# A change to a kernel

A Trainium2 kernel in raw Bass. Each change is traced through the code before it is run; then its result is given, and at the end why.

## The inputs

From the reference program:

~~~python
D_MODEL = 1024
BATCH = 1
SEQ = 512
DEPTH = 2
DEC_BATCH = 1
DEC_SEQ = 32
PAST_LEN = 256
CHUNK = 64
D_MIX = D_MODEL
D_POOL = D_MIX // 4
POOL_WINDOWS = (2, 4, 8, 16)
POOL_GROUP = D_POOL // len(POOL_WINDOWS)
POOL_HIST = max(POOL_WINDOWS) - 1
D_CONF = (D_MIX - D_POOL) // 2
CONF_WIDTH = 31
D_SC = D_MIX - D_POOL - D_CONF
SC_WIDTH = 3
D_IN = D_POOL + 2 * D_CONF + 3 * D_SC
PEER_HEADS = 8
PEER_NKEYS = 128
PEER_EXPERTS = PEER_NKEYS * PEER_NKEYS
PEER_TOPK = 16
PEER_DKEY = 128
PEER_DHALF = PEER_DKEY // 2
PEER_BLOCK = 128
EPS = 1e-6
kernel_name = 'hybrid_pool_conformer_shortconv_peer_step'
_drawn_inputs = setup_inputs
def setup_inputs(seed: int = 0) -> dict:
    key = jax.random.key(seed)
    ks = jax.random.split(key, 24)
    def nrm(k, shape, scale):
        return jax.random.normal(k, shape, jnp.float32) * scale
    return {
        'x_prompt': nrm(ks[0], (BATCH, SEQ, D_MODEL), 1.0),
        'x_sample': nrm(ks[1], (DEC_BATCH, DEC_SEQ, D_MODEL), 1.0),
        'state_pool': nrm(ks[2], (DEPTH, DEC_BATCH, POOL_HIST, D_POOL), 1.0),
        'state_dwconv': nrm(ks[3], (DEPTH, DEC_BATCH, CONF_WIDTH - 1, D_CONF), 0.5),
        'state_shortconv': nrm(ks[4], (DEPTH, DEC_BATCH, SC_WIDTH - 1, D_SC), 1.0),
        'g_mix': 1.0 + nrm(ks[5], (DEPTH, D_MODEL), 0.02),
        'w_in': nrm(ks[6], (DEPTH, D_MODEL, D_IN), D_MODEL ** -0.5),
        'w_pool': nrm(ks[7], (DEPTH, len(POOL_WINDOWS), POOL_GROUP, POOL_GROUP), POOL_GROUP ** -0.5),
        'pool_scale': 1.0 + nrm(ks[8], (DEPTH, D_POOL), 0.02),
        'w_dw': nrm(ks[9], (DEPTH, CONF_WIDTH, D_CONF), CONF_WIDTH ** -0.5),
        'b_dw': nrm(ks[10], (DEPTH, D_CONF), 0.02),
        'ln_g': 1.0 + nrm(ks[11], (DEPTH, D_CONF), 0.02),
        'ln_b': nrm(ks[12], (DEPTH, D_CONF), 0.02),
        'w_sc': nrm(ks[13], (DEPTH, SC_WIDTH, D_SC), SC_WIDTH ** -0.5),
        'w_out': nrm(ks[14], (DEPTH, D_MIX, D_MODEL), D_MIX ** -0.5),
        'g_ffn': 1.0 + nrm(ks[15], (DEPTH, D_MODEL), 0.02),
        'w_q': nrm(ks[16], (DEPTH, D_MODEL, PEER_HEADS * PEER_DKEY), D_MODEL ** -0.5),
        'sub_keys': nrm(ks[17], (DEPTH, PEER_HEADS, 2, PEER_NKEYS, PEER_DHALF), PEER_DHALF ** -0.5),
        'expert_u': nrm(ks[18], (DEPTH, PEER_EXPERTS, D_MODEL), D_MODEL ** -0.5),
        'expert_v': nrm(ks[19], (DEPTH, PEER_EXPERTS, D_MODEL), PEER_HEADS ** -0.5),
        'g_final': 1.0 + nrm(ks[20], (D_MODEL,), 0.02),
    }
def setup_inputs(seed=0):
    import zlib
    import numpy as np
    out = dict(_drawn_inputs(seed))
    spreads = {}
    factors = {'ln_b': 2.804, 'g_final': 2.953}
    for name, (base, spread) in spreads.items():
        noise = np.random.default_rng([zlib.crc32(name.encode()), seed]).standard_normal(out[name].shape)
        drawn = base * np.exp(spread * noise) if base else spread * noise
        out[name] = __import__('jax').numpy.asarray(drawn.astype(out[name].dtype))
    for name, factor in factors.items():
        out[name] = (out[name] * factor).astype(out[name].dtype)
    return out
~~~

## The kernel

This version passes the check below. Parts that the changes do not touch are left out, as marked.

~~~python
import math
from contextlib import ExitStack
import concourse.bass as bass
from concourse import mybir
ALU = mybir.AluOpType
ACT = mybir.ActivationFunctionType
AX = mybir.AxisListType
F32 = mybir.dt.float32
U32 = mybir.dt.uint32
I32 = mybir.dt.int32
P = 128
RING = 13
GROUP = 8
TICKS = 42
# ... lines 15 to 22 left out
QUARTERS = 4
QUARTERED = 2
GELU_AT = ((4, 6, 14, 27), (8, 16, 21, 27))
U_QUARTERS = ([8] * 4 + [16] * 2 + [6, 6, 1, 1, 1, 1, 8, 8] + [2] * 8 + [3, 3, 4, 3, 3],
              [4] * 8 + [2, 2, 2, 2, 8, 8, 4, 4] + [4, 6, 6, 8, 8] + [5, 5, 5, 6, 6, 5])
V_CLOSE = [2, 3, 3, 4, 4, 4] + [4] * 6 + [2] * 3
# ... lines 29 to 34 stand in the diff
V_WEIGHT = [4, 3, 3, 2, 3, 3, 3, 3, 6, 7, 7, 7, 6] + [2] * 11 + [3, 3, 3, 5] + [5] * 11 + [3, 3, 3]
V_ALONE = [2, 2, 2, 2, 3, 3, 3, 3, 7, 8, 7, 7, 5, 2, 3, 2, 3, 2, 4, 2, 2, 2, 2, 2, 6, 6, 2] + [4] * 8 + [2, 0, 4, 4, 2, 2, 2]
V_LATE = [3, 3, 3, 5] + [5] * 10 + [3, 3, 3]
# ... lines 38 to 58 stand in the diff
    SEQ, LS = A["x_prompt"].shape[1], A["x_sample"].shape[1]
    DP, DC, DSC = A["state_pool"].shape[3], A["state_dwconv"].shape[3], A["state_shortconv"].shape[3]
    HP, HC, HS = A["state_pool"].shape[2], A["state_dwconv"].shape[2], A["state_shortconv"].shape[2]
    NE = A["expert_u"].shape[1]
    HEADS, NK, DH = A["sub_keys"].shape[1], A["sub_keys"].shape[3], A["sub_keys"].shape[4]
    TOPK = 16
    KPICK = HEADS * TOPK
    DC8 = D // P
# ... lines 67 to 70 left out
    ITEMS = len(ORDER)
    COPIES = P // LS
    SPICK = KPICK // COPIES
# ... lines 74 to 79 stand in the diff
        return ORDER[m][1] == TILES - 1
    def first_tile(m):
        return ORDER[m][1] == 0
    def width(m):
        return LS if is_sample(m) else P
# ... lines 85 to 89 left out
        return sum(outputs_state(i) for i in range(m + 1))
    def samples(m):
        return sum(is_sample(i) for i in range(m + 1))
# ... lines 93 to 95 left out
        return sum(pairs(i) for i in range(m)) + pair + 1
    def upto(m, part=QUARTERS - 1):
        return QUARTERS + m if m else part + 1
    def weighed(m, part=QUARTERS - 1):
        return QUARTERS * m + part + 1 if m < QUARTERED else (QUARTERS - 1) * QUARTERED + m + 1
    def columns(m, part, quartered):
        return slice(SPICK * part, SPICK * (part + 1)) if m < quartered else slice(0, picks(m))
    def queried(m):
        return m + HEADS // 2
# ... lines 105 to 110 left out
    def share(weight, t0, t1, lo, hi, tick):
        if not t0 <= tick < t1:
            return range(0)
        whole = sum(weight[t0:t1])
        return range(*(lo + math.floor((hi - lo) * sum(weight[t0:t]) / whole + 1e-9) for t in (tick, tick + 1)))
# ... lines 116 to 127 stand in the diff
    def opening():
        first, second = ([key for tick in ticks for key in u_at(0, tick)] for ticks in (range(4), range(4, 6)))
# ... lines 130 to 138 stand in the diff
        engine.wait_ge(s_free[AT[key] % RING], AT[key] // RING + 1)
    def last_u(n):
        return "u", n, picks(n) - 1
    def last_v(v):
        return "v", v, width(v) - 1
# ... lines 144 to 148 left out
    def per_band(v):
        return width(v) // 4
    def bands(v):
# ... lines 152 to 158 stand in the diff
    assert [g for n in range(ITEMS + 1) for tick in range(TICKS) for g in groups_at(n, tick)] == GROUPS
    def ended(n, tick, ago):
        return [n] if QUARTERED <= n < ITEMS and tick == U_END[n] + ago else []
# ... lines 162 to 165 left out
    def sums_at(n, tick):
        return [(i, v) for i, (what, v, _, at) in enumerate(X_PLAN) if at == (n, tick) and what != "norm"]
    def norms_at(n, tick):
# ... lines 169 to 175 stand in the diff
        return moved(X_PLAN.index(next(x for x in X_PLAN if x[0] == "sum" and x[1] == v)) + 1)
    eu = A["expert_u"].rearrange("l e d -> (l e) d")
    ev = A["expert_v"].rearrange("l e d -> (l e) d")
    with ExitStack() as ctx:
        def sb(name, shape, dt=F32):
            return ctx.enter_context(nc.sbuf_tensor(name, shape, dt))
        def ps(name):
            return ctx.enter_context(nc.psum_tensor(name, [P, 1024], F32))
# ... lines 184 to 191 stand in the diff
        x_out = sb("x_out", [P, D])
        hT = sb("hT", [P, DC8, P])
        yT = hT
        xn = hT[:, :, :].rearrange("p c t -> p (c t)")
        work = sb("work", [P, 1440])
# ... lines 197 to 200 left out
        coefT = sb("coefT", [P, 2, P])
        ids = sb("ids", [P, KPICK], U32)
        idsT = sb("idsT", [P, 2, P], U32)
# ... lines 204 to 211 left out
        iota_f = sb("iota_f", [P, TOPK])
# ... lines 213 to 216 left out
        hsum = sb("hsum", [P, HEADS])
        rcnt = sb("rcnt", [P, CP, TOPK])
        eps = sb("eps", [P, 1])
# ... lines 220 to 225 stand in the diff
        FIRST_TAPS = HC + 1 - 8
        PARTS = ((0, 3), (3, 5), (5, 7), (7, 8))
        upper = work[:, 0:1024]
# ... lines 229 to 249 left out
        def laid_off(q):
            turn, o = divmod(LS - 1 + q, LS)
            return strip[:, LS * turn:LS * (turn + HALVES)].rearrange("p (s o) -> p s o", o=LS)[:, :, o]
        laid = laid_off(0)
# ... lines 254 to 259 stand in the diff
        p_conv = tri(psB[:, 0:384])
        p_mean, p_var = psB[:, 0:128], psB[:, 128:256]
        p_ya = tri(psB[:, 512:768])
        q0 = [tri(ps[:, o:o + 256]) for ps in (psB, psH) for o in (0, 512)]
        def scores0(pair, h, half, kept=False):
# ... lines 265 to 309 left out
        s_pC = sem("third_projection_made")
        s_mix = sem("x_projected_out")
        s_qry = sem("queries_made")
        s_sc2 = sem("last_scores_made")
# ... lines 314 to 353 left out
        s_h = sem("h_turned_back")
# ... lines 355 to 363 left out
        s_idsT = sem("turned_ids_ready")
        s_row = [sem(f"row_landed_{j}") for j in range(RING)]
        s_free = [sem(f"row_done_{j}") for j in range(RING)]
# ... lines 367 to 369 left out
        s_cT = sem("turned_coefficients_kept")
        s_strip = sem("coefficients_laid_out")
        s_xo = sem("x_out_loaded")
        s_yend = sem("sums_taken")
# ... lines 374 to 379 stand in the diff
        def rows_of(m):
            k = ORDER[m][1]
            return slice(k * P, k * P + width(m))
# ... lines 383 to 393 left out
        def _(sp):
            def load_params():
                for name, r, n in (("g_mix", 0, DC8), ("g_ffn", DC8, DC8), ("pool_scale", 2 * DC8, CP)):
                    sp.dma_start(rows[r:r + n, 1, 0:DEPTH * P].rearrange("c (l p) -> c l p", l=DEPTH),
                                 A[name].rearrange("l (c p) -> c l p", p=P)).then_inc(s_gn, 16)
                taps = rows[0:NCH, 0, 0:DEPTH * DC].rearrange("r (l c) -> r l c", l=DEPTH)
                for k, e in TAP_LOADS:
                    sp.dma_start(taps[TAP + k:TAP + e, :, :],
                                 A["w_dw"][:, k:e, :].rearrange("l r c -> r l c")).then_inc(s_prm, 16)
                sp.dma_start(taps[STAP:NCH, :, :], A["w_sc"].rearrange("l r c -> r l c")).then_inc(s_prm, 16)
                for name, r in (("b_dw", BIAS), ("ln_g", LNG), ("ln_b", LNB)):
                    sp.dma_start(taps[r:r + 1, :, :],
                                 A[name].rearrange("(a l) c -> a l c", a=1)).then_inc(s_prm, 16)
# ... lines 407 to 411 left out
            def load_w_out(l):
                sp.dma_start(w_out[:, :, :], A["w_out"][l].rearrange("(c p) n -> p c n", p=P)).then_inc(s_wout, 16)
            def load_w_q(l):
                sp.dma_start(w_q[:, :, :], A["w_q"][l].rearrange("(c p) n -> p c n", p=P)).then_inc(s_wq, 16)
# ... lines 416 to 435 left out
            def load_states(m):
                l = layer(m)
                sp.wait_ge(s_idsT, upto(m - 1))
                sp.dma_start(upper[0:HP, 0:DP], A["state_pool"][l, 0]).then_inc(s_hst, 16)
                sp.dma_start(upper[0:HC, DP:DP + DC], A["state_dwconv"][l, 0]).then_inc(s_hst, 16)
                sp.dma_start(upper[0:HS, DP + DC:D], A["state_shortconv"][l, 0]).then_inc(s_hst, 16)
            def store_states(m):
# ... lines 443 to 446 left out
                sp.dma_start(O["new_shortconv_" + o][l, 0], upper[0:HS, DP + DC:D]).then_inc(s_nso, 16)
            def mixer(m, tick):
# ... lines 449 to 452 left out
                if tick == X1:
                    sp.wait_ge(s_x1, m + 1)
                    sp.dma_start(x_mid[rows_of(m), :], xb[0:width(m), :]).then_inc(s_xst, 16)
                if tick == LOAD_X and m + 1 < ITEMS:
                    load_x(m + 1)
                if tick == LOAD_X and m == 0:
                    sp.wait_ge(s_k1, 1)
                    sp.dma_start(keys_1, x_out[:, :]).then_inc(s_k1st, 16)
            def banded(v, dram):
# ... lines 462 to 467 stand in the diff
                    else:
                        sp.wait_ge(s_k1st, 16)
                        sp.wait_ge(s_ids, routed(0, QUARTERS - 1))
                    sp.wait_ge(s_xst, 16 * (v + 1))
                    for chip, dram in banded(v, x_mid[rows_of(v), :]):
# ... lines 473 to 479 stand in the diff
                    sp.wait_ge(s_fin, NORMS.index(v) + 1)
                    k = ORDER[v][1]
# ... lines 482 to 484 left out
                if n == SWITCH:
                    before = sum(layer(m) == 0 for m in range(ITEMS))
                    if tick == SWITCH_W_IN:
                        sp.wait_ge(s_pC, before)
# ... lines 489 to 491 left out
                    if tick == SWITCH_W_OUT:
                        sp.wait_ge(s_mix, before)
                        load_w_out(1)
                    if tick == SWITCH_W_Q:
                        sp.wait_ge(s_qry, queried(before - 1))
                        load_w_q(1)
                        sp.wait_ge(s_sc2, before)
                        sp.wait_ge(s_k1st, 16)
                        sp.dma_start(keys[:, :, :].rearrange("p h n -> p (h n)"), keys_1).then_inc(s_k1ld, 16)
                if (n, tick) == (ITEMS - 1, 1):
                    sp.wait_ge(s_xst, 16 * ITEMS)
                    sp.wait_ge(s_xn2, ITEMS)
                    sp.wait_ge(s_qtT, turned(ITEMS - 1, 1))
# ... lines 505 to 520 left out
            sp.wait_ge(s_nso, 48 * state_count(ITEMS - 1))
            sp.wait_ge(s_xst, 16 * ITEMS)
        @block.gpsimd
        def _(pool):
            halved = [0]
            def add_halves(part, left):
                while left > 1:
                    half = (left + 1) // 2
                    nc.gpsimd.tensor_tensor(part[:, 0:left - half], part[:, 0:left - half], part[:, half:left],
                                            ALU.add).then_inc(s_pp, 1)
# ... lines 531 to 533 left out
            def first_conv():
# ... lines 535 to 538 left out
                nc.gpsimd.tensor_tensor(zc[:, CC - 1, :], prod[:, 0, :], prod[:, 16, :], ALU.add).then_inc(s_c2, 1)
                pool.wait_ge(s_p2, 3)
                add_halves(prod01, HC + 1 - FIRST_TAPS)
                pool.sem_inc(s_c1, 1)
            nc.gpsimd.memset(w_pool[:, :, :], 0.0).then_inc(s_wpz, 1)
            nc.gpsimd.memset(ident[:, :], 0.0).then_inc(s_const, 1)
            nc.gpsimd.iota(iota_i[:, :], pattern=[[1, TOPK]], base=0, channel_multiplier=0).then_inc(s_const, 1)
            pool.wait_ge(s_const, 2)
            nc.gpsimd.affine_select(out=ident[:, :], in_=ident[:, :], compare_op=ALU.not_equal, fill=1.0,
                                    base=0, pattern=[[-1, P]], channel_multiplier=1).then_inc(s_const, 1)
# ... lines 549 to 554 stand in the diff
                    table, index = eu, ids[:, i:i + 1]
                else:
                    if m == 0 and i % LS == 0:
                        pool.wait_ge(s_idsT, upto(0, i // LS))
                    elif i == 0:
                        pool.wait_ge(s_idsT, upto(m))
                    t = index_column(m, i)
                    table, index = ev, idsT[:, m % 2, t:t + 1]
                if at == RING - 1:
                    pool.wait_ge(s_sc2, 1)
                if at >= RING:
                    pool.wait_ge(s_free[j], at // RING)
                nc.gpsimd.indirect_dma_start(out=rows[:, j, :], out_offset=None, in_=table[:, :],
                                             in_offset=bass.IndirectOffsetOnAxis(ap=index, axis=0))\
                    .then_inc(s_row[j], 16)
        @block.scalar
        def _(act):
            steps = [0]
            def step(ins):
                ins.then_inc(act_step, 1)
                steps[0] += 1
            def settle():
                act.wait_ge(act_step, steps[0])
            def rms_std(src, junk, out, n, done):
                step(nc.scalar.activation(junk, src, ACT.Square, accum_out=stat[0:n, out:out + 1]))
                settle()
                nc.scalar.activation(stat[0:n, out + 1:out + 2], stat[0:n, out:out + 1], ACT.Sqrt,
                                     bias=eps[0:n, :], scale=1.0 / D).then_inc(done, 1)
            def norm_rows(m, col, inverted, done):
                act.wait_ge(inverted, m + 1)
                if m and col == 0:
                    act.wait_ge(s_h, m)
                nc.scalar.activation(xn, xb[:, :], ACT.Copy, scale=stat[:, col + 1:col + 2]).then_inc(done, 1)
            def keep_keys():
                act.wait_ge(s_ktT, 1)
                nc.scalar.copy(keys[:, :, :].rearrange("p h n -> p (h n)"), acc[:, :]).then_inc(s_kset, 1)
# ... lines 591 to 593 left out
            def mixer(m, tick):
# ... lines 595 to 647 left out
                if tick == NORM2 and m == 0:
                    act.wait_ge(s_t2, 1)
                    act.sem_inc(s_xn2, 1)
                elif tick == NORM2:
                    norm_rows(m, 2, s_inv2, s_xn2)
                if tick == SCORES:
                    act.wait_ge(s_qry, queried(m))
# ... lines 655 to 657 left out
                    for q in range(2):
                        cols = slice(512 * q, 512 * q + 512)
                        nc.scalar.copy(xb[:, cols], psB[:, cols]).then_inc(s_qt, 1)
# ... lines 661 to 666 left out
            def exponents(m, part):
                act.wait_ge(s_e, upto(m, part))
# ... lines 669 to 674 left out
            def gelu_of(n, part=0):
# ... lines 676 to 678 left out
                    nc.scalar.activation(dots[:, cols], dots[:, cols], ACT.Gelu).then_inc(s_gelu, 1)
                else:
# ... lines 681 to 686 stand in the diff
                nc.scalar.copy(coefT[:, n, LS * part:LS * (part + 1)], coef_turned[n][part]).then_inc(s_cT, 1)
            def keep_scores():
                act.wait_ge(s_sc2, 1)
                act.wait_ge(s_k1st, 16)
                nc.scalar.copy(x_out[:, :], psB[:, :]).then_inc(s_sck, 1)
            def lay_out_quarter(v, g):
                part, g4 = divmod(g, LS // GROUP)
                k = GROUPS.index((v, g))
                act.wait_ge(s_cT, weighed(v, part))
# ... lines 696 to 704 left out
                act.sem_inc(s_strip, 1)
            def lay_out(v, g):
                k = GROUPS.index((v, g))
                act.wait_ge(s_cT, weighed(v))
# ... lines 709 to 711 left out
                if v == QUARTERED and g < 2:
                    for q in range(1, COPIES):
                        step(nc.scalar.copy(laid_off(q)[:, k % 2 * GROUP:(k % 2 + 1) * GROUP], strip[:, 0:GROUP]))
                    settle()
                dst, src = laid[:, k % 2 * GROUP:(k % 2 + 1) * GROUP], coefT[:, v % 2, 0:width(v)]
# ... lines 717 to 726 stand in the diff
            def root_table():
                nc.scalar.activation(junk[:, :], eps[:, :], ACT.Sqrt)
            def first_products():
# ... lines 730 to 733 left out
                for k in range(1, HC + 1):
                    if k == 16:
                        settle()
                        act.sem_inc(s_p2, 1)
# ... lines 738 to 740 left out
                act.sem_inc(s_p2, 1)
# ... lines 742 to 746 left out
                act.sem_inc(s_p2, 1)
            def first_queries():
                for pair in range(HEADS // 2):
                    act.wait_ge(s_qry, pair + 1)
# ... lines 751 to 771 left out
            for n in range(ITEMS + 2):
                for tick in range(TICKS):
# ... lines 774 to 784 left out
                        keep_coefficients(v)
                    for i, v in norms_at(n, tick):
# ... lines 787 to 792 stand in the diff
                        else:
                            lay_out(v, g)
        @block.tensor
        def _(pe):
# ... lines 797 to 811 left out
            def turn_quarter_ids(part):
                pe.wait_ge(s_idf, upto(0, part))
                turn_quarter(ids_turned[part], idf[0], part).then_inc(s_iT, 1)
            def turn_quarter_coefficients(n, part):
                pe.wait_ge(s_coef, weighed(n, part))
                if (n, part) == (0, 1):
                    pe.wait_ge(s_idsT, upto(0, 2))
# ... lines 819 to 857 left out
            def mixer(m, tick):
# ... lines 859 to 1014 left out
                if tick == FINISH:
                    pe.wait_ge(s_idf, upto(m))
# ... lines 1017 to 1022 left out
            def turn_h(n):
                if n:
                    pe.wait_ge(s_cT, weighed(n - 1))
# ... lines 1026 to 1028 left out
                last.then_inc(s_h, 1)
            def turn_coefficients(n):
                pe.wait_ge(s_coef, weighed(n))
                turn_tile(n, psH, coef).then_inc(s_cturn, 1)
            def add_tokens(some):
                for _, v, i in some:
# ... lines 1035 to 1041 stand in the diff
                        pe.wait_ge(s_strip, k + 1)
                    landed(pe, ("v", v, i))
                    a, b = place(v, i)
                    first = (k % 2 * GROUP + i % GROUP + 1) * LS - 1 - (QUARTERS * b if v < QUARTERED else b)
                    start, stop = i < 4, i + 4 >= width(v)
                    for half in (0, 512):
# ... lines 1048 to 1053 stand in the diff
                def gated(part):
                    pe.wait_ge(s_win[part], 16)
                    for k in range(*PARTS[part]):
                        for c in range(CP, DC8):
                            last = nc.tensor.matmul(psB[:, c * P:(c + 1) * P], w_in[:, k, c * P:(c + 1) * P], hT[:, k, :],
                                                    start=k == 0 and c in (CP, 4), stop=k == DC8 - 1,
                                                    skip_group_check=True)
# ... lines 1061 to 1080 left out
            def first_queries():
                pe.wait_ge(s_hT2a, 1)
                pe.wait_ge(s_wq, 16)
                def queries(pair):
                    for k in range(DC8):
                        if k == 4 and pair == 0:
                            pe.wait_ge(s_hT2, 1)
                        for h in (2 * pair, 2 * pair + 1):
                            last = nc.tensor.matmul(q0[pair][:, h % 2, :], w_q[:, k, h * P:(h + 1) * P], hT[:, k, :],
                                                    start=k == 0 and h % 2 == 0, stop=k == DC8 - 1,
                                                    skip_group_check=True)
# ... lines 1092 to 1137 left out
            for n in range(ITEMS + 1):
                for tick in range(TICKS):
# ... lines 1140 to 1148 left out
                            turn_quarter_coefficients(n, part)
                    for v in ended(n, tick, TURN):
# ... lines 1151 to 1156 stand in the diff
                        for _ in mixer(n + 1, tick):
                            if tokens:
                                add_tokens(tokens[:some])
# ... lines 1160 to 1165 left out
        def _(dve):
            steps = [0]
            def step(ins):
                ins.then_inc(dve_step, 1)
                steps[0] += 1
            def settle(back=0):
                if steps[0] > back:
                    dve.wait_ge(dve_step, steps[0] - back)
            def chain(ins):
                step(ins)
                settle()
            def consts():
# ... lines 1178 to 1181 left out
                dve.sem_inc(s_ones, 1)
# ... lines 1183 to 1309 left out
            def top_keys(m, pair):
                q = pair // 2
                src = psA if q else psB
                some = [(h, half) for h in range(2) for half in range(2)]
# ... lines 1314 to 1332 left out
            def experts(m, pair):
# ... lines 1334 to 1357 left out
                if m == 0 or pair == pairs(m) - 1:
                    dve.sem_inc(s_idf, 1)
                chain(nc.vector.tensor_scalar(ids[:, o:o + SPICK], idf[m][:, o:o + SPICK],
                                              float(layer(m) * NE), None, ALU.add))
                dve.sem_inc(s_ids, 1)
            def logits(m, part=0):
                cols = columns(m, part, 1)
                heads = (cols.stop - cols.start) // TOPK
                b3 = best[:, cols].rearrange("p (h k) -> p h k", k=TOPK)
                chain(nc.vector.tensor_copy(hsum[:, 0:heads], b3[:, :, 0]))
                chain(nc.vector.tensor_tensor(b3, b3, hsum[:, 0:heads].unsqueeze(2).to_broadcast([P, heads, TOPK]),
# ... lines 1369 to 1375 stand in the diff
                                              None, ALU.add))
                dve.sem_inc(s_idsT, 1)
            def turned_quarter(part):
                dve.wait_ge(s_iT, upto(0, part))
                chain(nc.vector.tensor_scalar(idsT[:, 0, LS * part:LS * (part + 1)], ids_turned[part],
                                              float(layer(0) * NE), None, ALU.add))
                dve.sem_inc(s_idsT, 1)
            def softmax(m, part=0):
# ... lines 1384 to 1387 left out
                dve.wait_ge(s_exp, upto(m, part))
                if m:
                    dve.wait_ge(s_cturn, weighed(m - 1))
# ... lines 1391 to 1425 left out
            def mixer(m, tick):
# ... lines 1427 to 1498 left out
                elif tick == X1:
                    dve.wait_ge(s_mix, m + 1)
                    nc.vector.tensor_tensor(xb[:, :], psA[:, :], xb[:, :], ALU.add).then_inc(s_x1, 1)
# ... lines 1502 to 1504 left out
                if tick == HT2_SET and m == 0:
                    dve.wait_ge(s_t2a, 1)
                    scale_turned(psB, l, DC8, 0, 4).then_inc(s_hT2a, 1)
                    dve.wait_ge(s_t2, 1)
                    scale_turned(psB, l, DC8, 4, DC8).then_inc(s_hT2, 1)
                    dve.wait_ge(s_std2, 1)
                    invert_std(FIRST_STD).then_inc(s_inv2, 1)
                elif tick == HT2_SET:
                    dve.wait_ge(s_t2, m + 1)
                    scale_turned(psB, l, DC8).then_inc(s_hT2, 1)
# ... lines 1515 to 1524 left out
            def weigh(n, part=0):
                cols = columns(n, part, QUARTERED)
                dve.wait_ge(s_gelu, weighed(n, part))
                nc.vector.tensor_tensor(coef[:, cols], dots[:, cols], gates[:, cols], ALU.mult)\
                    .then_inc(s_coef, 1)
            def take_row(n, r):
                j = AT["u", n, r] % RING
                if r == 0:
                    dve.wait_ge(s_h, n + 1)
                landed(dve, ("u", n, r))
                nc.vector.tensor_tensor_reduce(rows[:, j, :], rows[:, j, :], psH[:, :], 1.0, 0.0,
# ... lines 1536 to 1544 stand in the diff
                dve.wait_ge(s_fstd, NORMS.index(v) + 1)
                chain(invert_std(col, n))
                nc.vector.scalar_tensor_tensor(out=x_out[0:n, :], in0=x_out[0:n, :], scalar=stat[0:n, col + 1:col + 2],
                                               in1=xb[0:n, :], op0=ALU.mult, op1=ALU.mult).then_inc(s_fin, 1)
# ... lines 1549 to 1570 left out
            for n in range(ITEMS + 2):
                for tick in range(TICKS):
# ... lines 1573 to 1578 left out
                    picked = u_at(n, tick)
# ... lines 1580 to 1585 left out
                    if n == 0:
                        for _ in first_routing(tick):
                            if picked:
                                take_row(n, picked.pop(0)[2])
                    if n + 1 < ITEMS:
# ... lines 1591 to 1596 stand in the diff
        'pool_scale', 'w_dw', 'b_dw', 'ln_g', 'ln_b', 'w_sc', 'w_out', 'g_ffn', 'w_q', 'sub_keys', 'expert_u',
        'expert_v', 'g_final']
_OUTS = ['y_prompt', 'y_sample', 'new_pool_prompt', 'new_dwconv_prompt', 'new_shortconv_prompt',
         'new_pool_sample', 'new_dwconv_sample', 'new_shortconv_sample']
def kernel(**inputs):
# ... lines 1602 to 1607 left out
    for name in _INS:
        a = _np.ascontiguousarray(inputs[name])
        arrays[f"in_{name}"] = a
        ins[name] = nc.dram_tensor(f"in_{name}", a.shape, _mybir.dt.from_np(a.dtype), kind="ExternalInput").ap()
# ... lines 1612 to 1614 left out
    for _ in range(2):
# ... lines 1616 to 1622 left out
~~~

## The check

Each version is built for the chip and then run in the instruction-level simulator with its race detector on. The run must end, and the outputs must be finite and agree with the reference within bounds. A version can fail by a data race, a semaphore race, a deadlock, NaN or inf, wrong values, a read of memory that it has not written, or a refusal by the build. The simulator fills memory that was never written with NaN and refuses most reads of bytes that still belong to an earlier tile.

## Change 1, to the kernel above

~~~diff
--- before.py
+++ after.py
@@ -29,6 +29,10 @@
 V_QUARTERS = ([0] * 5 + [32, 0, 2, 5, 5, 5, 5, 1, 1, 0, 2, 2, 1, 1, 1, 1, 2, 2, 2, 3, 3, 2] + V_CLOSE,
               [0] * 9 + [6, 6, 6, 2, 2, 2, 2, 0, 2, 1, 2, 1, 2, 2, 2, 3, 3, 2] + V_CLOSE)
 PARKED = 3
+DENSE = (6, 8)
+QUAD = 4
+SPILL_AT, RELOAD_AT = (6, 29), (8, 12)
+S_PLAN = {9: (33, 42, 0, 28), 10: (0, 31, 28, 128)}
 ORDER = [(0, 0), (0, 1), (0, 2), (0, 3), (0, 4), (1, 0), (1, 1), (1, 4), (1, 2), (1, 3)]
 U_WEIGHT = [0, 5, 5, 6, 7, 7, 7, 7] + [0] * 34
 U_LONG = [0, 6, 6, 7, 7, 8, 7, 8, 0, 0, 0, 0, 1, 6, 6] + [5] * 9 + [7, 7] + [0] * 16
@@ -38,21 +42,23 @@
 V_CONV = [1] * 8 + [6] * 4 + [0] * 13 + V_LATE
 V_SHORT = [0.5] * 8 + [6] * 4 + [0] * 13 + V_LATE
 V_LIGHT = [1] * 8 + [4] * 4 + [0.5] * 13 + V_LATE
-V_OWN = {0: V_QUARTERS[0], 1: V_QUARTERS[1], 2: V_CONV, 3: V_LIGHT, 4: V_ALONE, 5: V_SHORT, 6: V_LIGHT, 7: V_ALONE, 8: V_SHORT}
-U_END = [27, 27, 26, 26, 8, 26, 26, 8, 26, 26]
+V_OWN = {0: V_QUARTERS[0], 1: V_QUARTERS[1], 2: V_CONV, 3: V_LIGHT, 4: V_ALONE, 5: V_SHORT, 6: V_LIGHT, 7: V_ALONE, 8: V_SHORT, 9: [1] * 42,
+         10: [2] * 31 + [5] * 11}
+U_END = [27, 27, 26, 26, 8, 26, 26, 8, 26, 32]
+U_OWN = {9: [4] * 32}
+HOT_AT = {9: [2] * 32}
 GELU, WEIGH, TURN = 0, 1, 2
 V_PLAN = {0: [(0, 42, 0, 0, 128)], 1: [(0, 42, 1, 0, 96)],
           2: [(0, 25, 1, 96, 128), (29, 42, 2, 0, 56)],
           3: [(0, 25, 2, 56, 84), (25, 35, 2, 84, 128)], 4: [(0, 36, 3, 0, 128), (37, 42, 4, 0, 14)],
-          5: [(1, 14, 4, 14, 32), (29, 42, 5, 0, 56)],
-          6: [(0, 25, 5, 56, 84), (25, 35, 5, 84, 128)], 7: [(0, 36, 6, 0, 128), (37, 42, 7, 0, 14)],
-          8: [(1, 14, 7, 14, 32), (29, 42, 8, 0, 56)], 9: [(0, 25, 8, 56, 128), (29, 42, 9, 0, 48)],
-          10: [(0, 42, 9, 48, 128)]}
+          5: [(1, 14, 4, 14, 32), (29, 42, 5, 0, 40)],
+          6: [(0, 42, 5, 40, 88)], 7: [(0, 36, 5, 88, 128)],
+          8: [(0, 42, 7, 0, 12)], 9: [(0, 31, 7, 12, 32), (37, 42, 9, 0, 10)],
+          10: [(0, 42, 9, 10, 128)]}
 X_PLAN = [("sum", 0, (0, 36), (1, 2)), ("sum", 1, (2, 10), (2, 27)), ("sum", 2, (3, 10), (3, 36)),
-          ("sum", 3, (4, 10), (4, 36)), ("sum", 4, (5, 8), (5, 15)), ("sum", 5, (6, 10), (6, 36)),
-          ("sum", 6, (7, 10), (7, 36)), ("sum", 7, (8, 8), (8, 15)), ("norm", 5, (9, 2), (9, 4)),
-          ("norm", 6, (9, 8), (9, 10)), ("norm", 7, (9, 14), (9, 16)), ("both", 8, (9, 18), (9, 27)),
-          ("both", 9, (10, 20), (11, 0))]
+          ("sum", 3, (4, 10), (4, 36)), ("sum", 4, (5, 8), (5, 15)), ("sum", 5, (7, 10), (7, 36)),
+          ("sum", 7, (8, 10), (9, 32)), ("norm", 5, (9, 33), (9, 36)), ("norm", 7, (9, 39), (10, 0)),
+          ("both", 6, (10, 20), (11, 0)), ("both", 8, (11, 1), (11, 2)), ("both", 9, (11, 3), (11, 4))]
 SWITCH, SWITCH_W_IN, SWITCH_W_OUT, SWITCH_W_Q = 3, 9, 19, 27
 def build(nc, A, O):
     DEPTH, D = A["g_mix"].shape
@@ -74,6 +80,7 @@
     HALVES = 2 * GROUP
     assert (CP, CC, CS, DC8, KPICK, NK, DH, COPIES, SPICK) == (2, 3, 3, 8, 128, 128, 64, 4, 32)
     assert sorted(ORDER) == [(l, k) for l in range(DEPTH) for k in range(TILES)]
+    GATHERED = [v for v in range(ITEMS) if v not in DENSE]
     def layer(m):
         return ORDER[m][0]
     def is_sample(m):
@@ -116,12 +123,22 @@
     def picks(n):
         return SPICK if is_sample(n) else KPICK
     def u_at(n, tick):
+        if n in U_OWN:
+            return [("u", n, r) for r in share(U_OWN[n], 0, U_END[n], 0, picks(n), tick)]
         if 0 <= n < QUARTERED:
             return [("u", n, r) for r in range(sum(U_QUARTERS[n][:tick]), sum(U_QUARTERS[n][:tick + 1]))]
         return [("u", n, r) for r in share(U_LONG if U_END[n] > 8 else U_WEIGHT, 0, U_END[n], 0, picks(n), tick)] if 0 <= n < ITEMS else []
     def v_at(n, tick):
         weight = V_OWN.get(n, V_WEIGHT)
         return [("v", v, i) for t0, t1, v, lo, hi in V_PLAN.get(n, ()) for i in share(weight, t0, t1, lo, hi, tick)]
+    def s_at(n, tick):
+        if n not in S_PLAN:
+            return []
+        t0, t1, lo, hi = S_PLAN[n]
+        return [("s", DENSE, b) for b in share([1] * TICKS, t0, t1, lo, hi, tick)]
+    def hot_at(n, tick):
+        counts = HOT_AT.get(n, [])
+        return range(sum(counts[:tick]), sum(counts[:tick + 1]))
     def merged(some, others):
         both = [((i + 0.5) / len(part), p, key) for p, part in enumerate((some, others)) for i, key in enumerate(part)]
         return [key for _, _, key in sorted(both)]
@@ -130,9 +147,9 @@
         some = [key for tick in range(6) for key in v_at(0, tick)]
         return first[:-PARKED - 1] + merged(first[-PARKED - 1:], some[:PARKED]) + merged(second, some[PARKED:])
     FETCHES = opening() + [key for n in range(ITEMS + 1) for tick in range(0 if n else 6, TICKS)
-                           for key in v_at(n, tick) + u_at(n, tick)]
+                           for key in merged(s_at(n, tick), v_at(n, tick)) + u_at(n, tick)]
     AT = {key: i for i, key in enumerate(FETCHES)}
-    assert len(AT) == sum(picks(v) + width(v) for v in range(ITEMS))
+    assert len(AT) == sum(picks(v) for v in range(ITEMS)) + sum(width(v) for v in GATHERED) + NK
     def landed(engine, key):
         engine.wait_ge(s_row[AT[key] % RING], 16 * (AT[key] // RING + 1))
     def done(engine, key):
@@ -152,7 +169,7 @@
         return 4 if is_sample(v) else 1
     def spread(v):
         return P if is_sample(v) else width(v)
-    GROUPS = [(v, g) for v in range(ITEMS) for g in range(width(v) // GROUP)]
+    GROUPS = [(v, g) for v in GATHERED for g in range(width(v) // GROUP)]
     def groups_at(n, tick):
         after = v_at(n, tick + 1) if tick + 1 < TICKS else v_at(n + 1, 0)
         return [(v, i // GROUP) for _, v, i in after if i % GROUP == 0]
@@ -169,7 +186,9 @@
         return [(i, v) for i, (what, v, _, at) in enumerate(X_PLAN) if at == (n, tick) and what != "sum"]
     SUMS = [v for what, v, _, _ in X_PLAN if what != "norm"]
     NORMS = [v for what, v, _, _ in X_PLAN if what != "sum"]
-    assert SUMS == list(range(ITEMS))
+    assert sorted(SUMS) == list(range(ITEMS)) and [v for v in SUMS if v in GATHERED] == GATHERED
+    def summed(v):
+        return SUMS.index(v) + 1
     def moved(entries):
         return 16 * sum(bands(X_PLAN[i][1]) for i in range(entries))
     def stored(v):
@@ -184,8 +203,8 @@
         def sem(name):
             return ctx.enter_context(nc.semaphore(name))
         w_in = sb("w_in_sb", [P, DC8, D_IN])
-        w_out = sb("w_out_sb", [P, DC8, D])
-        w_q = sb("w_q_sb", [P, DC8, D])
+        w_oq = sb("w_out_q_sb", [P, 2, DC8, D])
+        w_out, w_q = w_oq[:, 0, :, :], w_oq[:, 1, :, :]
         keys = sb("keys", [P, HEADS, NK])
         rows = sb("rows", [P, RING, D])
         xb = sb("x_mix", [P, D])
@@ -220,6 +239,18 @@
         junk = sb("junk", [P, 1])
         x_mid = nc.dram_tensor("x_mid", [SEQ + LS, D], F32).ap()
         keys_1 = nc.dram_tensor("keys_1", [P, HEADS * NK], F32).ap()
+        kept_coef = nc.dram_tensor("kept_coef", [P, P], F32).ap()
+        kept_ids = nc.dram_tensor("kept_ids", [P, P], U32).ap()
+        w_in_all = w_in[:, :, :].rearrange("p c n -> p (c n)")
+        spread_w = [w_in_all[:, 0:NK * P].rearrange("p (j t) -> p j t", t=P),
+                    w_oq[:, :, :, :].rearrange("p q c n -> p (q c n)").rearrange("p (j t) -> p j t", t=P)]
+        aside = w_in_all[:, NK * P:NK * P + 8 * P].rearrange("p (k t) -> p k t", t=P)
+        sides = [aside[:, 0:2, :], aside[:, 2:4, :]]
+        side_bits = aside[:, 4:6, :].bitcast(U32)
+        coef_back, ids_back = aside[:, 6, :], aside[:, 7, :].bitcast(U32)
+        hot = [buf.rearrange("p c t -> p (c t)").rearrange("p (s q n) -> p s q n", s=2, q=QUAD)
+               for buf in (hT[:, :, :], keys[:, :, :])]
+        count_row = work[:, 1040:1040 + NK]
         NCH = HC + 1 + 3 + HS + 1
         TAP, BIAS, LNG, LNB, STAP = 0, HC + 1, HC + 2, HC + 3, HC + 4
         TAP_LOADS = ((0, 16), (16, 24), (24, 28), (28, HC + 1))
@@ -254,6 +285,8 @@
         psA, psB, psH, acc = ps("psA"), ps("psB"), ps("psH"), ps("acc")
         def tri(ap):
             return ap.rearrange("p (c t) -> p c t", t=P)
+        spread_ps = [tri(ps[:, o:o + 512]) for ps in (psB, psA) for o in (0, 512)]
+        dense_acc = dict(zip(DENSE, (psA, psB)))
         p_u, p_val, p_gate = tri(psB[:, 0:256]), tri(psB[:, 256:640]), tri(psB[:, 640:1024])
         p_sh, p_sb = tri(psA[:, 0:384]), tri(psA[:, 384:768])
         p_sc01, p_sc2 = tri(psA[:, 768:1024]), tri(psB[:, 896:1024])
@@ -374,6 +407,11 @@
         s_fstd = sem("final_std")
         s_fin = sem("final_normed")
         s_xost = sem("x_out_stored")
+        s_spill = sem("first_dense_tile_kept")
+        s_back = sem("first_dense_tile_back")
+        s_hot = sem("one_hots_made")
+        s_spread = sem("weights_spread")
+        s_wide = sem("spread_weights_copied")
         dve_step = sem("dve_step")
         act_step = sem("act_step")
         block = ctx.enter_context(nc.Block())
@@ -462,6 +500,17 @@
                 size = width(v) // bands(v)
                 return [(x_out[q * LS:q * LS + size, :], dram[q * size:(q + 1) * size, :]) for q in range(bands(v))]
             def edges(n, tick):
+                if (n, tick) == SPILL_AT:
+                    a = DENSE[0]
+                    sp.wait_ge(s_idsT, upto(a))
+                    sp.wait_ge(s_cT, weighed(a))
+                    sp.dma_start(kept_coef, coefT[:, a % 2, :]).then_inc(s_spill, 16)
+                    sp.dma_start(kept_ids, idsT[:, a % 2, :]).then_inc(s_spill, 16)
+                if (n, tick) == RELOAD_AT:
+                    sp.wait_ge(s_pC, ITEMS)
+                    sp.wait_ge(s_spill, 32)
+                    sp.dma_start(coef_back, kept_coef).then_inc(s_back, 16)
+                    sp.dma_start(ids_back, kept_ids).then_inc(s_back, 16)
                 for i, v in loads_at(n, tick):
                     if i:
                         sp.wait_ge(s_xost, moved(i))
@@ -473,7 +522,7 @@
                         sp.dma_start(chip, dram).then_inc(s_xo, 16)
                 for i, v in sums_at(n, tick):
                     if X_PLAN[i][0] == "sum":
-                        sp.wait_ge(s_yend, v + 1)
+                        sp.wait_ge(s_yend, summed(v))
                         for chip, dram in banded(v, x_mid[rows_of(v), :]):
                             sp.dma_start(dram, chip).then_inc(s_xost, 16)
                 for i, v in norms_at(n, tick):
@@ -549,6 +598,12 @@
             first_conv()
             for at, (kind, m, i) in enumerate(FETCHES):
                 j = at % RING
+                if kind == "s":
+                    pool.wait_ge(s_free[j], at // RING)
+                    nc.gpsimd.dma_start(out=rows[:, j, :],
+                                        in_=A["expert_v"][layer(m[0])].rearrange("(i n) d -> i n d", n=NK)[:, i, :])\
+                        .then_inc(s_row[j], 16)
+                    continue
                 if kind == "u":
                     if i % SPICK == 0:
                         pool.wait_ge(s_ids, routed(m, i // SPICK))
@@ -681,6 +736,8 @@
                     nc.scalar.activation(dots[:, cols], dots[:, cols], ACT.Gelu, scale=first_scale).then_inc(s_gelu, 1)
             def keep_coefficients(n):
                 act.wait_ge(s_cturn, weighed(n))
+                if n == DENSE[0] + 2:
+                    act.wait_ge(s_spill, 32)
                 nc.scalar.copy(coefT[:, n % 2, 0:width(n)], psH[:, 0:width(n)]).then_inc(s_cT, 1)
             def keep_quarter(n, part):
                 act.wait_ge(s_cturn, weighed(n, part))
@@ -717,10 +774,20 @@
                 dst = dst.rearrange("p (b a) -> p b a", a=4)
                 src = src.rearrange("p (a b) -> p b a", a=4)[:, g * GROUP // 4:(g + 1) * GROUP // 4, :]
                 nc.scalar.copy(dst, src).then_inc(s_strip, 1)
+            def keep_spread(k):
+                x, q = divmod(k, P // QUAD)
+                if k == 0:
+                    act.wait_ge(s_pC, ITEMS)
+                if q == 0 and x:
+                    act.wait_ge(s_mix, ITEMS)
+                    act.wait_ge(s_qry, queried(ITEMS - 1))
+                act.wait_ge(s_spread, k + 1)
+                nc.scalar.copy(spread_w[x][:, :, QUAD * q:QUAD * (q + 1)].rearrange("p j t -> p t j"), spread_ps[k % 4])\
+                    .then_inc(s_wide, 1)
             def final_std(i, v):
                 n = spread(v)
                 if X_PLAN[i][0] == "both":
-                    act.wait_ge(s_yend, v + 1)
+                    act.wait_ge(s_yend, summed(v))
                 else:
                     act.wait_ge(s_xo, moved(i + 1))
                 rms_std(x_out[0:n, :], work[0:n, 0:D], final_column(v), n, s_fstd)
@@ -787,6 +854,8 @@
                         final_std(i, v)
                     if n + 1 < ITEMS:
                         mixer(n + 1, tick)
+                    for k in hot_at(n, tick):
+                        keep_spread(k)
                     for v, g in groups_at(n, tick):
                         if v < QUARTERED:
                             lay_out_quarter(v, g)
@@ -1035,7 +1104,7 @@
                     at = AT["v", v, i]
                     k = GROUPS.index((v, i // GROUP))
                     if i == 0 and v:
-                        pe.wait_ge(s_yend, v)
+                        pe.wait_ge(s_yend, summed(GATHERED[GATHERED.index(v) - 1]))
                     if i == 0 and v == 0:
                         pe.wait_ge(s_idsT, upto(0, 1))
                     if i % GROUP == 0:
@@ -1048,6 +1117,29 @@
                         last = nc.tensor.matmul(acc[LS * a:LS * (a + 1), half:half + 512], strip[:, first:first + LS],
                                                 rows[:, at % RING, half:half + 512], start=start, stop=stop,
                                                 skip_group_check=True)
+                    last.then_inc(s_free[at % RING], 1)
+            def spread_weights(k):
+                if k == 0:
+                    pe.wait_ge(s_idsT, upto(ITEMS - 1))
+                if k >= 4:
+                    pe.wait_ge(s_wide, k - 3)
+                pe.wait_ge(s_hot, k + 1)
+                for q in range(QUAD):
+                    last = nc.tensor.matmul(spread_ps[k % 4][:, q, :], hot[k % 2][:, 0, q, :], hot[k % 2][:, 1, q, :],
+                                            start=True, stop=True)
+                last.then_inc(s_spread, 1)
+            def add_experts(some):
+                for key in some:
+                    _, _, b = key
+                    at = AT[key]
+                    if b == 0:
+                        pe.wait_ge(s_wide, len(DENSE) * P // QUAD)
+                    landed(pe, key)
+                    for x, v in enumerate(DENSE):
+                        for half in (0, 512):
+                            last = nc.tensor.matmul(dense_acc[v][:, half:half + 512], spread_w[x][:, b, :],
+                                                    rows[:, at % RING, half:half + 512],
+                                                    start=b == 0, stop=b == NK - 1, skip_group_check=True)
                     last.then_inc(s_free[at % RING], 1)
             def first_projection():
                 pe.wait_ge(s_hT, 1)
@@ -1151,6 +1243,9 @@
                         turn_coefficients(v)
                     if tick == TURN_H and n + 1 < ITEMS:
                         turn_h(n + 1)
+                    for k in hot_at(n, tick):
+                        spread_weights(k)
+                    add_experts(s_at(n, tick))
                     tokens = v_at(n, tick)
                     some = 8 if (n, tick) == (0, 5) else 4
                     if n + 1 < ITEMS:
@@ -1369,7 +1464,9 @@
                                               ALU.subtract))
                 dve.sem_inc(s_e, 1)
             def turned_ids(m):
-                if m >= 2:
+                if m - 2 == DENSE[0]:
+                    dve.wait_ge(s_spill, 32)
+                elif m >= 2:
                     done(dve, last_v(m - 2))
                 dve.wait_ge(s_iT, upto(m))
                 chain(nc.vector.tensor_scalar(idsT[:, m % 2, 0:width(m)], psA[:, 0:width(m)], float(layer(m) * NE),
@@ -1536,9 +1633,47 @@
                                                ALU.mult, ALU.add, dots[:, r:r + 1]).then_inc(s_free[j], 1)
             def take_sums(i, v):
                 n = spread(v)
-                done(dve, last_v(v))
+                if v in DENSE:
+                    done(dve, ("s", DENSE, NK - 1))
+                else:
+                    done(dve, last_v(v))
                 dve.wait_ge(s_xo, moved(i + 1))
-                nc.vector.tensor_tensor(x_out[0:n, :], acc[0:n, :], x_out[0:n, :], ALU.add).then_inc(s_yend, 1)
+                nc.vector.tensor_tensor(x_out[0:n, :], (dense_acc[v] if v in DENSE else acc)[0:n, :], x_out[0:n, :], ALU.add).then_inc(s_yend, 1)
+            def hot_sides(x):
+                ids_t = ids_back if x == 0 else idsT[:, DENSE[1] % 2, :]
+                if x == 0:
+                    dve.wait_ge(s_back, 32)
+                    dve.wait_ge(s_h, ITEMS)
+                    dve.wait_ge(s_sc2, ITEMS)
+                    chain(nc.vector.scalar_tensor_tensor(
+                        out=count_row.rearrange("p (a b) -> p a b", b=TOPK),
+                        in0=iota_f[:, 0:NK // TOPK].unsqueeze(2).to_broadcast([P, NK // TOPK, TOPK]),
+                        scalar=float(TOPK), in1=iota_f[:, 0:TOPK].unsqueeze(1).to_broadcast([P, NK // TOPK, TOPK]),
+                        op0=ALU.mult, op1=ALU.add))
+                step(nc.vector.tensor_scalar(side_bits[:, 0, :], ids_t, 7, NK - 1,
+                                             ALU.logical_shift_right, ALU.bitwise_and))
+                step(nc.vector.tensor_scalar(side_bits[:, 1, :], ids_t, NK - 1, None, ALU.bitwise_and))
+                settle()
+                chain(nc.vector.tensor_copy(sides[x], side_bits))
+            def one_hots(k):
+                x, q = divmod(k, P // QUAD)
+                if q == 0:
+                    hot_sides(x)
+                    if x:
+                        dve.wait_ge(s_cT, weighed(DENSE[1]))
+                if k >= 2:
+                    dve.wait_ge(s_spread, k - 1)
+                coef_t = coef_back if x == 0 else coefT[:, DENSE[1] % 2, :]
+                t = QUAD * q
+                step(nc.vector.tensor_tensor(hot[k % 2][:, 0, :, :],
+                                             count_row.unsqueeze(1).to_broadcast([P, QUAD, NK]),
+                                             sides[x][:, 0, t:t + QUAD].unsqueeze(2).to_broadcast([P, QUAD, NK]),
+                                             ALU.is_equal))
+                for i in range(QUAD):
+                    step(nc.vector.tensor_scalar(hot[k % 2][:, 1, i, :], count_row, sides[x][:, 1, t + i:t + i + 1],
+                                                 coef_t[:, t + i:t + i + 1], ALU.is_equal, ALU.mult))
+                settle()
+                dve.sem_inc(s_hot, 1)
             def final_norm(v):
                 n, col = spread(v), final_column(v)
                 dve.wait_ge(s_gfin, 16)
@@ -1591,6 +1726,11 @@
                         for _ in mixer(n + 1, tick):
                             if picked:
                                 take_row(n, picked.pop(0)[2])
+                    for k in hot_at(n, tick):
+                        one_hots(k)
+                        for _ in range(2):
+                            if picked:
+                                take_row(n, picked.pop(0)[2])
                     for _, _, r in picked:
                         take_row(n, r)
 _INS = ['x_prompt', 'x_sample', 'state_pool', 'state_dwconv', 'state_shortconv', 'g_mix', 'w_in', 'w_pool',
~~~

### Trace

1. Diff, in order.
 - Constants: DENSE (6, 8), QUAD 4, SPILL_AT/RELOAD_AT, S_PLAN; V_OWN, U_END[9]=32, U_OWN, HOT_AT; new V_PLAN and X_PLAN.
 - GATHERED; `u_at`, `s_at`, `hot_at`, FETCHES, its assert, GROUPS, SUMS, `summed`.
 - SBUF: w_out and w_q merged into w_oq; views of w_in, w_oq, hT, keys and work[:, 1040:1168]; DRAM kept_coef and kept_ids.
 - PSUM: spread_ps over psB/psA, dense_acc psA/psB. Semaphores s_spill, s_back, s_hot, s_spread, s_wide.
 - SP: spill, reload, and a `summed` wait. Pool: dense block loads into rows.
 - ACT: s_spill wait in `keep_coefficients`, `keep_spread`, `summed` in `final_std`.
 - PE: `summed` in add_tokens, spread_weights, add_experts.
 - DVE: `turned_ids` wait, take_sums, hot_sides, one_hots.

2. Plan counts. Items 4 and 7 of ORDER are samples (width 32). Tile 5: 0–40 at n=5, 40–88 at n=6, 88–128 at n=7. Tile 7: 0–12 at n=8, 12–32 at n=9. Tile 9: 0–10, then 10–128. Dense blocks: 28 + 100 = 128. u of item 9: 4 x 32 = 128. Groups come out in order 0..5, 7, 9, so the asserts hold. SUMS is 0,1,2,3,4,5,7,6,8,9, whose gathered part matches GATHERED.

3. Space. w_in has 8 x 2176 = 17408 columns; the spread needs 16384 and `aside` 1024, which fits exactly. w_oq is 2 x 8 x 1024 = 16384, exact. hT and keys hold 1024 each = 2 x 4 x 128. Growth of SBUF is nil. Each one-hot product is 128 columns, so four fill one 2 KiB bank.

4. Do the dense weights address the right expert? The load takes `[:, i, :]` of `(i n) d`, so partition p holds expert 128p+b. The spread product has M = high seven bits and N = low seven bits times the coefficient; `spread_w[x][:, b, :]` is then [high, token]. Layer offset 16384 disappears under `NK - 1` masks. The values agree.

5. Are w_in and w_oq free when overwritten? The SP reload waits `s_pC, ITEMS`; hot_sides waits `s_back, 32`, so `sides` follows it. keep_spread(0) waits s_pC; at k=32 it waits s_mix and s_qry. Their last readers are covered.

6. Is tile 6's slot 0 of idsT and coefT kept? Spill waits `s_idsT, upto(6)` and `s_cT, weighed(6)`; turned_ids(8) and keep_coefficients(8) wait `s_spill, 32`, both DMAs complete. Closed, with the full count of 32 reached only when both have landed, as the Trainium skill's DMA page requires.

7. Sums on acc. Tile 7's first token waits summed(5)=6, and that sum is taken at (7,36) before (8,0). Tile 9's first token at (9,37) waits summed(7)=7, taken at (9,32). In order.

8. The other idsT slot: what does turned_ids wait on for odd items, now that tiles 5 and 7 finish later? The code is `if m - 2 == DENSE[0]` (only m=8), `elif m >= 2: done(dve, last_v(m - 2))`. For m=9 that is last_v(7) = ("v", 7, 31); done waits s_free at `AT[key] // RING + 1`. That slot's count reaches the value only when PE issues and completes token 31 of tile 7. Formerly tile 7 ended at (8,13). Now V_PLAN[9] has `(0, 31, 7, 12, 32)`, with weight 1 each tick: at tick 30 the share runs floor(12+20*30/31)=31 to 32. Token 31 is in (9,30).

9. What stands before (9,30) on PE? At (9,0), HOT_AT gives k=0,1 and the loop runs `spread_weights(k)` ahead of the tokens. It begins `if k == 0: pe.wait_ge(s_idsT, upto(ITEMS - 1))`. upto(9) = 4+9 = 13. The increments are four from turned_quarter and one from each turned_ids(1..9): 13 needs turned_ids(9) itself.

10. Can another event satisfy either wait? turned_ids(9) increments s_idsT after its `done` wait. That wait needs a PE matmul at (9,30). PE is in order and is held at (9,0). Thus DVE waits on PE token 31, and PE waits on DVE's idsT. The order of turned_ids within the unprinted part of the DVE mixer does not matter, because the two waits alone form the cycle. Could s_free of that slot be met earlier? Each fetch in a slot is freed once and the value counts this one, so no.

11. Same test for m=7: it waits ("v", 5, 127). `(0, 36, 5, 88, 128)` in V_PLAN[7] places it at (7,35); formerly it was at (6,34). PE turns ids of item 7 in its mixer at n=6 (`FINISH`, s_idf), and DVE's matching call is in left-out lines. If it stands in mixer(7), DVE halts in n=6. Pool then fetches v5 rows mixed with the 32 u rows of item 7 in ticks 0–7 of n=7. Only DVE's take_row frees u rows, and the ring has 13 slots. Pool therefore stops before reaching row 127. This cycle would be met earlier, at n=6, but rests on the unprinted call site.

12. Other places. one_hots waits s_spread k-1 at k>=2, and spread_weights waits s_wide k-3 at k>=4: consistent alone. The first dense matmul waits s_wide 64, so psA and psB are drained. hT and keys as one-hot buffers are guarded by s_h and s_sc2 at ITEMS. count_row lies outside work[0:1024]; unprinted uses of work are not decided here. No earlier certain fault appears.

13. Weighing. Most overlays are guarded, but stretching tiles 5 and 7 leaves the idsT reuse wait pointing at rows consumed later. The item 9 cycle is certain on every schedule from printed lines, and the item 7 cycle probably comes first; both are hangs. The forecast is a run that stops with engines waiting on each other.

Verdict before the run: it deadlocks (chance of passing: 4 in 100).

### Result

The version deadlocked.

~~~text
DeadlockException: Deadlock detected!
simulate(): machine quiescent with 9 timeline(s) still parked — deadlock:
  Core 0: ACT waits for DVE, DVE waits for PE, PE waits for ACT.
  Core 0: ACT is stuck at I-9196 (Activation, kernel.py:634): turned_ids_ready (Sem187) is 10 and must be >= 11. DVE I-21218 (EventSemaphore, just before kernel.py:1488) would add 1, but comes 2 instructions after I-21215, where DVE is stuck; 2 more instructions would add to it.
  Core 0: DVE is stuck at I-21215 (EventSemaphore, just before kernel.py:1472): row_done_8 (Sem209) is 110 and must be >= 116. PE I-13332 (Matmult, kernel.py:1117) would add 1, but comes 27 instructions after I-13296, where PE is stuck; 46 more instructions would add to it.
  Core 0: PE is stuck at I-13296 (EventSemaphore, just before kernel.py:1117): coefficients_laid_out (Sem218) is 79 and must be >= 80. ACT I-9201 (TensorCopy, kernel.py:776) would add 1, but comes 4 instructions after I-9196, where ACT is stuck; 24 more instructions would add to it.
  Core 0: PL is stuck at I-6118 (RegisterMove, just before kernel.py:622): row_done_2 (Sem203) is 110 and must be >= 111. PE I-13298 (Matmult, kernel.py:1117) would add 1, but comes 2 instructions after I-13296, where PE is stuck; 47 more instructions would add to it.
  Core 0: SP is stuck at 
~~~

## Trying a fix

Step 11 found it: DVE's `row_done_8` wait (110 of 116) is `turned_ids(7)` on `last_v(5)`; ACT needs `turned_ids_ready` 11, `upto(7)`; PE needs `coefficients_laid_out` 80, group (5, 11). SP's line is cut. Tiles 5 and 7 must end before their slots' reuse; restored ticks supply that.

~~~diff
--- before.py
+++ after.py
@@ -52,7 +52,7 @@
           2: [(0, 25, 1, 96, 128), (29, 42, 2, 0, 56)],
           3: [(0, 25, 2, 56, 84), (25, 35, 2, 84, 128)], 4: [(0, 36, 3, 0, 128), (37, 42, 4, 0, 14)],
-          5: [(1, 14, 4, 14, 32), (29, 42, 5, 0, 40)],
-          6: [(0, 42, 5, 40, 88)], 7: [(0, 36, 5, 88, 128)],
-          8: [(0, 42, 7, 0, 12)], 9: [(0, 31, 7, 12, 32), (37, 42, 9, 0, 10)],
+          5: [(1, 14, 4, 14, 32), (29, 42, 5, 0, 56)],
+          6: [(0, 25, 5, 56, 84), (25, 35, 5, 84, 128)], 7: [(37, 42, 7, 0, 14)],
+          8: [(1, 14, 7, 14, 32)], 9: [(37, 42, 9, 0, 10)],
           10: [(0, 42, 9, 10, 128)]}
 X_PLAN = [("sum", 0, (0, 36), (1, 2)), ("sum", 1, (2, 10), (2, 27)), ("sum", 2, (3, 10), (3, 36)),
~~~

Tile 5 ends by (6, 34) and tile 7 by (8, 13), so `turned_ids(7)`, `turned_ids(9)` and the `coefT` write of item 7 follow the old slot's last use. Tile 7 starts at (7, 37), after the sum of tile 5 at (7, 36); group order and 128 dense blocks stay. The main risk is a fault hidden so far in the one-hot overlays of `work`, `w_in` or PSUM, none of which has run yet. Chance of passing: 62 in 100.

The patched version passed the check.

The run confirms that the restored ticks break the hang and that the dense path for tiles 6 and 8 passes the check; it was not run on a chip. The patch cures the fault and gives up stretching tiles 5 and 7. Its `9:` entry was not tested alone.

## Why change 1 failed

`turned_ids(m)` may not reuse its half of `idsT` before tile m-2's last token is done, unless that tile was spilled. The rule stands in `done(dve, last_v(m - 2))`. Before the change the plan protected it: tile 5 ended at (6, 34), with no token of it left for n=7, where item 8 is prepared. The waits are ordinary semaphores on in-order queues, so a chip would hang too; not run.

The trace in hindsight. The forecast of a deadlock was right. Step 11 named the reported wait, `turned_ids(7)` on token ("v", 5, 127), but left its call site to unprinted lines and closed the cycle through Pool's ring. The message closes it through ACT's strip layout and fits the n=6 placement, though neither that call nor ACT's wait for `upto(7)` is printed. Steps 8 to 10 decided the forecast with a second cycle, item 9; their counts (token 31 at (9,30), value 13) hold, but the run stopped earlier, so that cycle was not reached. The patched version lacks it: `8: [(1, 14, 7, 14, 32)]` ends tile 7 within n=8.

Step 8, "Formerly tile 7 ended at (8,13)": it was (8,11), since `V_SHORT` is zero at ticks 12 and 13. Step 12, "No earlier certain fault appears", missed `coefT`: `keep_coefficients(7)` overwrites columns 0 to 31 of tile 5's half with no wait for that tile. PE turns those coefficients at (7, 10), while groups (5, 13) to (5, 15) are laid out at (7, 12) or later. ACT's tick for that copy is not printed and the run stopped before it, so wrong values there are inferred; the patch removes this overlap too.

To carry over. When a schedule change delays a tile's last consumer, find every reuse of the buffers that the tile still needs, whether a wait or only program order guards it. Where a wait guards it, check that the waiting engine does not have to pass it before another engine can let the consumer run; where only order does, check that the reuse still comes after the last use.
